# Weight-buffer hand-over around the last output tile of the FFN down projection: deferred hi/lo split of the next weight piece, and fixed three-piece bounds

A Trainium2 kernel in Tile, reviewed for correctness before it was run.

## The reference

~~~python
import math
import jax, jax.numpy as jnp
from jax import lax
import numpy as np
D_MODEL = 1024
BATCH = 1
SEQ = 512
DEPTH = 2
GRID_W = 64
EPS = 1e-6
Q_BLOCK = 128
ROPE_THETA = 10000.0
NEG_INF = -1e30
N_GROUPS = 4
GROUP_WIDTH = D_MODEL // N_GROUPS
MIX_WIDTH = N_GROUPS * GROUP_WIDTH
D_FF = 256 * ((8 * D_MODEL // 3 + 255) // 256)
NA_HEAD_DIM = 64
NA_HEADS = GROUP_WIDTH // NA_HEAD_DIM
NA_KH = 8
NA_KW = 16
MLA_HEADS = 4
MLA_V = GROUP_WIDTH // MLA_HEADS
MLA_NOPE = 64
MLA_ROPE = 32
MLA_Q_RANK = D_MODEL // 4
MLA_KV_RANK = D_MODEL // 8
DIFF_HEADS = 4
DIFF_V = GROUP_WIDTH // DIFF_HEADS
DIFF_QK = DIFF_V // 2
GQA_HEADS = 4
GQA_KV_HEADS = 2
GQA_DIM = GROUP_WIDTH // GQA_HEADS
T5_BUCKETS = 32
T5_MAX_DIST = 128
A_IN = 3 * NA_HEADS * NA_HEAD_DIM
B_IN = MLA_Q_RANK + MLA_KV_RANK + MLA_ROPE
C_IN = 3 * DIFF_HEADS * DIFF_V
D_IN = (GQA_HEADS + 2 * GQA_KV_HEADS) * GQA_DIM
IN_WIDTH = A_IN + B_IN + C_IN + D_IN
IN_SPLITS = [A_IN, A_IN + B_IN, A_IN + B_IN + C_IN]
kernel_name = 'hybrid_parallel_heads_encoder'
def rms_norm(x, g):
    xf = x.astype(jnp.float32)
    y = xf * lax.rsqrt(jnp.mean(xf * xf, axis=-1, keepdims=True) + EPS)
    return (y * g.astype(jnp.float32)).astype(x.dtype)
def swiglu(h, w_gate, w_up, w_down):
    return (jax.nn.silu(h @ w_gate) * (h @ w_up)) @ w_down
def rope_angles(pos, dim):
    inv = jnp.exp(-math.log(ROPE_THETA) * jnp.arange(0, dim, 2, dtype=jnp.float32) / dim)
    return pos.astype(jnp.float32)[:, None] * inv[None, :]
def apply_rope(x, ang):
    half = x.shape[-1] // 2
    xf = x.astype(jnp.float32)
    x1, x2 = xf[..., :half], xf[..., half:]
    cos, sin = jnp.cos(ang), jnp.sin(ang)
    return jnp.concatenate([x1 * cos - x2 * sin, x1 * sin + x2 * cos], axis=-1).astype(x.dtype)
def axial_rope(x, ang_row, ang_col):
    half = x.shape[-1] // 2
    return jnp.concatenate([apply_rope(x[..., :half], ang_row), apply_rope(x[..., half:], ang_col)], axis=-1)
def t5_bucket(rel):
    half = T5_BUCKETS // 2
    max_exact = half // 2
    n = jnp.abs(rel)
    large = max_exact + (jnp.log(jnp.maximum(n, 1).astype(jnp.float32) / max_exact)
                         / math.log(T5_MAX_DIST / max_exact) * (half - max_exact)).astype(jnp.int32)
    large = jnp.minimum(large, half - 1)
    return jnp.where(rel > 0, half, 0) + jnp.where(n < max_exact, n, large)
def sweep_query_blocks(block_fn, *q_arrays):
    b, s = q_arrays[0].shape[:2]
    nb = s // Q_BLOCK
    blocks = tuple(jnp.swapaxes(a.reshape((b, nb, Q_BLOCK) + a.shape[2:]), 0, 1) for a in q_arrays)
    out = lax.map(lambda a: block_fn(*a), (jnp.arange(nb, dtype=jnp.int32),) + blocks)
    out = jnp.swapaxes(out, 0, 1)
    return out.reshape((b, s) + out.shape[3:])
def neighbourhood_attention(q, k, v, rpb):
    b, s, h, d = q.shape
    rows = s // GRID_W
    kh = min(NA_KH, rows)
    n_cb = GRID_W // NA_KW
    kb = 2 * NA_KW
    r = jnp.arange(rows)
    row_idx = jnp.clip(r - kh // 2, 0, rows - kh)[:, None] + jnp.arange(kh)[None, :]
    cb_start = jnp.clip(jnp.arange(n_cb) * NA_KW - NA_KW // 2, 0, GRID_W - kb)
    col_idx = cb_start[:, None] + jnp.arange(kb)[None, :]
    q_col = jnp.arange(GRID_W).reshape(n_cb, NA_KW)
    q_start = jnp.clip(q_col - NA_KW // 2, 0, GRID_W - NA_KW)
    kc = col_idx[:, None, :]
    valid = (kc >= q_start[..., None]) & (kc < q_start[..., None] + NA_KW)
    dr = row_idx - r[:, None] + NA_KH - 1
    dc = jnp.clip(kc - q_col[..., None] + NA_KW - 1, 0, 2 * NA_KW - 2)
    bias = rpb[:, dr[:, :, None, None, None], dc[None, None]]
    bias = jnp.transpose(bias, (1, 3, 4, 0, 2, 5)).astype(jnp.float32)
    qg = q.reshape(b, rows, n_cb, NA_KW, h, d)
    kg = k.reshape(b, rows, GRID_W, h, d)[:, row_idx][:, :, :, col_idx]
    vg = v.reshape(b, rows, GRID_W, h, d)[:, row_idx][:, :, :, col_idx]
    logits = jnp.einsum('brcqhd,brkcjhd->brcqhkj', qg, kg,
                        preferred_element_type=jnp.float32) * (d ** -0.5) + bias
    logits = jnp.where(valid[:, :, None, None, :], logits, NEG_INF)
    p = jax.nn.softmax(logits.reshape(logits.shape[:-2] + (kh * kb,)), axis=-1)
    p = p.reshape(logits.shape).astype(v.dtype)
    out = jnp.einsum('brcqhkj,brkcjhd->brcqhd', p, vg)
    return out.reshape(b, s, h, d)
def dense_attention(q, k, v):
    scale = q.shape[-1] ** -0.5
    def block(i, qb):
        logits = jnp.einsum('bqhd,bkhd->bhqk', qb, k, preferred_element_type=jnp.float32) * scale
        p = jax.nn.softmax(logits, axis=-1).astype(v.dtype)
        return jnp.einsum('bhqk,bkhd->bqhd', p, v)
    return sweep_query_blocks(block, q)
def gqa_attention(q, k, v):
    b, s, hq, d = q.shape
    hkv = k.shape[2]
    qg = q.reshape(b, s, hkv, hq // hkv, d)
    scale = d ** -0.5
    def block(i, qb):
        logits = jnp.einsum('bqngd,bknd->bngqk', qb, k, preferred_element_type=jnp.float32) * scale
        p = jax.nn.softmax(logits, axis=-1).astype(v.dtype)
        return jnp.einsum('bngqk,bknd->bqngd', p, v)
    return sweep_query_blocks(block, qg).reshape(b, s, hq, d)
def diff_attention(q, k, v, lam, t5_table):
    s = q.shape[1]
    scale = q.shape[-1] ** -0.5
    kpos = jnp.arange(s, dtype=jnp.int32)
    def block(i, qb):
        qpos = i * Q_BLOCK + jnp.arange(Q_BLOCK, dtype=jnp.int32)
        bias = t5_table[t5_bucket(kpos[None, :] - qpos[:, None])]
        bias = jnp.transpose(bias, (2, 0, 1)).astype(jnp.float32)
        logits = jnp.einsum('bqhmd,bkhmd->bhmqk', qb, k,
                            preferred_element_type=jnp.float32) * scale + bias[None, :, None]
        p = jax.nn.softmax(logits, axis=-1)
        w = (p[:, :, 0] - lam * p[:, :, 1]).astype(v.dtype)
        return jnp.einsum('bhqk,bkhd->bqhd', w, v)
    return sweep_query_blocks(block, q)
def neighbourhood_mixer(p, q_norm, k_norm, rpb, beta):
    b, s, _ = p.shape
    p = p.reshape(b, s, 3, NA_HEADS, NA_HEAD_DIM)
    q = rms_norm(p[:, :, 0], q_norm)
    k = rms_norm(p[:, :, 1], k_norm)
    y = neighbourhood_attention(q, k, p[:, :, 2], rpb)
    return rms_norm(y.reshape(b, s, GROUP_WIDTH), beta)
def mla_mixer(p, q_lat_norm, w_uq, kv_lat_norm, w_ukv, q_norm, k_norm, beta, ang):
    b, s, _ = p.shape
    c_q, c_kv, k_rope = jnp.split(p, [MLA_Q_RANK, MLA_Q_RANK + MLA_KV_RANK], axis=-1)
    q = (rms_norm(c_q, q_lat_norm) @ w_uq).reshape(b, s, MLA_HEADS, MLA_NOPE + MLA_ROPE)
    kv = (rms_norm(c_kv, kv_lat_norm) @ w_ukv).reshape(b, s, MLA_HEADS, MLA_NOPE + MLA_V)
    k_nope, v = kv[..., :MLA_NOPE], kv[..., MLA_NOPE:]
    k_rope = jnp.broadcast_to(k_rope[:, :, None, :], (b, s, MLA_HEADS, MLA_ROPE))
    k = jnp.concatenate([k_nope, k_rope], axis=-1)
    q = rms_norm(q, q_norm)
    k = rms_norm(k, k_norm)
    q = jnp.concatenate([q[..., :MLA_NOPE], apply_rope(q[..., MLA_NOPE:], ang)], axis=-1)
    k = jnp.concatenate([k[..., :MLA_NOPE], apply_rope(k[..., MLA_NOPE:], ang)], axis=-1)
    y = dense_attention(q, k, v)
    return rms_norm(y.reshape(b, s, GROUP_WIDTH), beta)
def diff_mixer(p, q_norm, k_norm, lam_params, subln, t5_table, lambda_init):
    b, s, _ = p.shape
    pq, pk, pv = jnp.split(p, 3, axis=-1)
    q = rms_norm(pq.reshape(b, s, DIFF_HEADS, 2, DIFF_QK), q_norm)
    k = rms_norm(pk.reshape(b, s, DIFF_HEADS, 2, DIFF_QK), k_norm)
    v = pv.reshape(b, s, DIFF_HEADS, DIFF_V)
    lp = lam_params.astype(jnp.float32)
    lam = jnp.exp(jnp.sum(lp[0] * lp[1])) - jnp.exp(jnp.sum(lp[2] * lp[3])) + lambda_init
    y = diff_attention(q, k, v, lam, t5_table)
    y = rms_norm(y, subln) * (1.0 - lambda_init)
    return y.reshape(b, s, GROUP_WIDTH)
def gqa_mixer(p, q_norm, k_norm, beta, ang_row, ang_col):
    b, s, _ = p.shape
    nq = GQA_HEADS * GQA_DIM
    nk = GQA_KV_HEADS * GQA_DIM
    pq, pk, pv = jnp.split(p, [nq, nq + nk], axis=-1)
    q = rms_norm(pq.reshape(b, s, GQA_HEADS, GQA_DIM), q_norm)
    k = rms_norm(pk.reshape(b, s, GQA_KV_HEADS, GQA_DIM), k_norm)
    v = pv.reshape(b, s, GQA_KV_HEADS, GQA_DIM)
    q = axial_rope(q, ang_row, ang_col)
    k = axial_rope(k, ang_row, ang_col)
    y = gqa_attention(q, k, v)
    return rms_norm(y.reshape(b, s, GROUP_WIDTH), beta)
def diff_lambda_init(layer):
    return 0.8 - 0.6 * math.exp(-0.3 * layer)
def setup_inputs(seed: int = 0) -> dict:
    key = jax.random.key(seed)
    ks = iter(jax.random.split(key, 64))
    L = DEPTH
    def nrm(shape, scale):
        return scale * jax.random.normal(next(ks), shape, jnp.float32)
    def gain(shape):
        return 1.0 + nrm(shape, 0.05)
    return {
        'x': nrm((BATCH, SEQ, D_MODEL), 1.0),
        'ffn1_norm': gain((L, D_MODEL)),
        'ffn1_w_gate': nrm((L, D_MODEL, D_FF), D_MODEL ** -0.5),
        'ffn1_w_up': nrm((L, D_MODEL, D_FF), D_MODEL ** -0.5),
        'ffn1_w_down': nrm((L, D_FF, D_MODEL), D_FF ** -0.5),
        'mix_norm': gain((L, D_MODEL)),
        'w_in': nrm((L, D_MODEL, IN_WIDTH), D_MODEL ** -0.5),
        'na_q_norm': gain((L, NA_HEAD_DIM)),
        'na_k_norm': gain((L, NA_HEAD_DIM)),
        'na_rpb': nrm((L, NA_HEADS, 2 * NA_KH - 1, 2 * NA_KW - 1), 0.1),
        'na_beta': gain((L, GROUP_WIDTH)),
        'mla_q_lat_norm': gain((L, MLA_Q_RANK)),
        'mla_w_uq': nrm((L, MLA_Q_RANK, MLA_HEADS * (MLA_NOPE + MLA_ROPE)), MLA_Q_RANK ** -0.5),
        'mla_kv_lat_norm': gain((L, MLA_KV_RANK)),
        'mla_w_ukv': nrm((L, MLA_KV_RANK, MLA_HEADS * (MLA_NOPE + MLA_V)), MLA_KV_RANK ** -0.5),
        'mla_q_norm': gain((L, MLA_NOPE + MLA_ROPE)),
        'mla_k_norm': gain((L, MLA_NOPE + MLA_ROPE)),
        'mla_beta': gain((L, GROUP_WIDTH)),
        'diff_q_norm': gain((L, DIFF_QK)),
        'diff_k_norm': gain((L, DIFF_QK)),
        'diff_lambda': nrm((L, 4, DIFF_QK), 0.1),
        'diff_subln': gain((L, DIFF_V)),
        'gqa_q_norm': gain((L, GQA_DIM)),
        'gqa_k_norm': gain((L, GQA_DIM)),
        'gqa_beta': gain((L, GROUP_WIDTH)),
        'w_out': nrm((L, MIX_WIDTH, D_MODEL), MIX_WIDTH ** -0.5),
        'ffn2_norm': gain((L, D_MODEL)),
        'ffn2_w_gate': nrm((L, D_MODEL, D_FF), D_MODEL ** -0.5),
        'ffn2_w_up': nrm((L, D_MODEL, D_FF), D_MODEL ** -0.5),
        'ffn2_w_down': nrm((L, D_FF, D_MODEL), D_FF ** -0.5),
        'final_norm': gain((L, D_MODEL)),
        't5_bias': nrm((T5_BUCKETS, DIFF_HEADS), 0.1),
    }
def reference(x, ffn1_norm, ffn1_w_gate, ffn1_w_up, ffn1_w_down, mix_norm, w_in,
              na_q_norm, na_k_norm, na_rpb, na_beta,
              mla_q_lat_norm, mla_w_uq, mla_kv_lat_norm, mla_w_ukv, mla_q_norm, mla_k_norm, mla_beta,
              diff_q_norm, diff_k_norm, diff_lambda, diff_subln,
              gqa_q_norm, gqa_k_norm, gqa_beta, w_out,
              ffn2_norm, ffn2_w_gate, ffn2_w_up, ffn2_w_down, final_norm, t5_bias):
    s = x.shape[1]
    t = jnp.arange(s, dtype=jnp.int32)
    ang_seq = rope_angles(t, MLA_ROPE)[None, :, None, :]
    ang_row = rope_angles(t // GRID_W, GQA_DIM // 2)[None, :, None, :]
    ang_col = rope_angles(t % GRID_W, GQA_DIM // 2)[None, :, None, :]
    for l in range(DEPTH):
        x = x + 0.5 * swiglu(rms_norm(x, ffn1_norm[l]), ffn1_w_gate[l], ffn1_w_up[l], ffn1_w_down[l])
        h = rms_norm(x, mix_norm[l])
        pa, pb, pc, pd = jnp.split(h @ w_in[l], IN_SPLITS, axis=-1)
        ya = neighbourhood_mixer(pa, na_q_norm[l], na_k_norm[l], na_rpb[l], na_beta[l])
        yb = mla_mixer(pb, mla_q_lat_norm[l], mla_w_uq[l], mla_kv_lat_norm[l], mla_w_ukv[l],
                       mla_q_norm[l], mla_k_norm[l], mla_beta[l], ang_seq)
        yc = diff_mixer(pc, diff_q_norm[l], diff_k_norm[l], diff_lambda[l], diff_subln[l],
                        t5_bias, diff_lambda_init(l))
        yd = gqa_mixer(pd, gqa_q_norm[l], gqa_k_norm[l], gqa_beta[l], ang_row, ang_col)
        x = x + jnp.concatenate([ya, yb, yc, yd], axis=-1) @ w_out[l]
        x = x + 0.5 * swiglu(rms_norm(x, ffn2_norm[l]), ffn2_w_gate[l], ffn2_w_up[l], ffn2_w_down[l])
        x = rms_norm(x, final_norm[l])
    return x
_drawn_inputs = setup_inputs
def setup_inputs(seed=0):
    import zlib
    import numpy as np
    out = dict(_drawn_inputs(seed))
    spreads = {}
    factors = {'na_q_norm': 3.239,
     'na_k_norm': 3.154,
     'mla_q_lat_norm': 3.202,
     'mla_q_norm': 3.775,
     'mla_k_norm': 2.972,
     'diff_q_norm': 4.471,
     'diff_k_norm': 3.992,
     'gqa_q_norm': 3.746,
     'gqa_k_norm': 3.017,
     'ffn2_norm': 2.854}
    for name, (base, spread) in spreads.items():
        noise = np.random.default_rng([zlib.crc32(name.encode()), seed]).standard_normal(out[name].shape)
        drawn = base * np.exp(spread * noise) if base else spread * noise
        out[name] = __import__('jax').numpy.asarray(drawn.astype(out[name].dtype))
    for name, factor in factors.items():
        out[name] = (out[name] * factor).astype(out[name].dtype)
    return out
~~~

## The kernel before

This version gave wrong values:

~~~text
output 0 (1, 512, 1024): relative error 1.140e+00 (under 2e-2 is asked for); farthest at (0, 164, 785): -3.6304690837860107 for 2.365579843521118
~~~

Parts that the change does not touch are left out, as marked.

~~~python
import contextlib
import heapq
import math
from contextlib import ExitStack
import numpy as np
import concourse.bass as bass
import concourse.tile as tile
from concourse import mybir
from concourse._compat import with_exitstack
F32 = mybir.dt.float32
F32R = mybir.dt.float32r
I32 = mybir.dt.int32
AF = mybir.ActivationFunctionType
ALU = mybir.AluOpType
AX = mybir.AxisListType
PSUM = bass.MemoryType.PSUM
P = 128
T = 512
NB = 4
D = 1024
KD = D // P
EPS = 1e-6
NEG = -1e30
GRID_W = 64
ROWS = T // GRID_W
BANKS = {"mm": 2, "st": 1, "po": 1, "sc": 2, "tr": 2}
PACE = {"c0": 2.0, "c1": 2.0, "d0": 3.0, "d1": 3.0, "b": 3.0, "a0": 1.0, "a1": 1.0}
G_F1, G_MIX, G_F2, G_FIN = 0, 8, 16, 24
G_NAQ, G_NAK, G_NAB = 32, 33, 34
G_LQ, G_LKV = 36, 38
G_BQN, G_BQR, G_BKN, G_BKR, G_BB = 39, 40, 41, 42, 43
G_CQ, G_CK, G_CS = 45, 46, 47
G_DQ, G_DK, G_DB = 48, 49, 50
NG = 52
K_ID, K_Z64, K_Z32, K_ONE, K_ONE32, K_E64, K_E32 = 0, 128, 160, 208, 240, 272, 272 + 256
NK = K_E32 + 256
class Plan:
    QUEUES = ("vector", "scalar", "gpsimd", "tensor", "sync")
    LATENCY = (0.16, 0.175, 0.11, 0.23, 0.08)
    def __init__(self, tc):
        self.tc, self.ops, self.offset = tc, [], 0
    class Engine:
        def __init__(self, plan, real, q):
            self.plan, self.real, self.q = plan, real, q
        def __getattr__(self, name):
            call, plan = getattr(self.real, name), self.plan
            def later(*a, **kw):
                plan.ops.append((self.q, len(plan.ops) - plan.offset, call, name, a, kw))
            return later
    def engine(self, real):
        nc = self.tc.nc
        return self.Engine(self, real, next(i for i, q in enumerate(self.QUEUES) if getattr(nc, q) is real))
    @contextlib.contextmanager
    def ahead(self, n):
# ... lines 55 to 67 left out
    def operands(a, kw):
        is_ap = lambda v: hasattr(v, "tensor") or hasattr(v, "mls")
        outs = [kw[k] for k in ("out", "accum_out") if k in kw]
        ins = [v for k, v in kw.items() if k not in ("out", "accum_out") and is_ap(v)]
        rest = [v for v in a if is_ap(v)]
        if "out" not in kw:
            outs.append(rest.pop(0))
        return outs, ins + rest
    @staticmethod
    def cost(q, name, outs, ins, kw):
# ... lines 78 to 81 left out
        if q == 0:
            return 0.069 + n / 960.0 * (1.1 if name == "scalar_tensor_tensor" and n > 32 else 1.0)
        if q == 1:
            return (0.05 if psum else 0.093) + n / 1196.0 + 0.093 * (sum(free(ap) == 1 for ap in ins) + ("accum_out" in kw))
# ... lines 86 to 94 left out
    def schedule(queue, rank, costs, before, after):
        left, when, starts = [len(b) for b in before], [0.0] * len(queue), [0.0] * len(queue)
        coming, ready, free = [[] for _ in range(5)], [[] for _ in range(5)], [0.0] * 5
        for i, n in enumerate(left):
            if not n:
                heapq.heappush(coming[queue[i]], (0.0, i))
        for _ in queue:
            t, q = min((free[q] if ready[q] else max(free[q], coming[q][0][0]), q) for q in range(5) if ready[q] or coming[q])
            while coming[q] and coming[q][0][0] <= t:
                i = heapq.heappop(coming[q])[1]
                heapq.heappush(ready[q], (rank[i], i))
# ... lines 106 to 108 left out
            for j, lag in after[i]:
                when[j] = max(when[j], free[q] + lag)
                left[j] -= 1
                if not left[j]:
                    heapq.heappush(coming[queue[j]], (when[j], j))
        return starts
    def issue(self):
        ops, self.ops = self.ops, None
        writes, reads, deps, costs, tails, reads_of, turn = {}, {}, [], [], [], [], {}
        def over(a, b):
            return a[0] < b[1] and b[0] < a[1] and a[2] < b[3] and b[2] < a[3]
        def inside(a, b):
            return b[0] <= a[0] and a[1] <= b[1] and b[2] <= a[2] and a[3] <= b[3]
        for i, (q, _, _, name, a, kw) in enumerate(ops):
            outs, ins = self.operands(a, kw)
# ... lines 124 to 132 left out
            for t, r in wr:
                writes[t] = [e for e in writes.get(t, []) if not inside(e[0], r)] + [(r, i)]
                reads[t] = [e for e in reads.get(t, []) if not inside(e[0], r)]
            if q == 3:
                d |= {turn[wr[0][0]]} if wr[0][0] in turn else set()
# ... lines 138 to 141 left out
        for i, d in enumerate(deps):
            for j in d:
                q = ops[j][0]
                lag = tails[j] + (self.LATENCY[q] if q != ops[i][0] or q < 3 and j in reads_of[i] else 0.0)
                before[i].append((j, lag))
                after[j].append((i, lag))
# ... lines 148 to 152 left out
            starts = self.schedule(queue, [-(t + c) for t, c in zip(back, costs)], costs, before, after)
        order = sorted((t, i) for i, t in enumerate(starts))
        with self.tc.manual_schedule():
            for _, i in order:
                call, a, kw = ops[i][2], *ops[i][4:]
                call(*a, **kw)
@with_exitstack
def tile_encoder(ctx: ExitStack, tc: tile.TileContext, xT, wf, wd, win, wout, wuq, wukv, gains, lamp, rpb, t5,
                 kconst, krope, konehot, kmask, out):
    nc = tc.nc
    L = gains.shape[1]
    NF = wf.shape[2] // 2
    plan = Plan(tc)
    V, S, G, TE, DMA = (plan.engine(e) for e in (nc.vector, nc.scalar, nc.gpsimd, nc.tensor, nc.sync))
    const = ctx.enter_context(tc.tile_pool(name="const", bufs=1))
    xp = ctx.enter_context(tc.tile_pool(name="xp", bufs=1))
    wp = ctx.enter_context(tc.tile_pool(name="wp", bufs=2))
    sm = ctx.enter_context(tc.tile_pool(name="sm", bufs=2))
    ar = ctx.enter_context(tc.tile_pool(name="arena", bufs=1))
    arenas = {F32: ar.tile([P, 18 * T], F32, name="plain", bufs=1), F32R: ar.tile([P, 44 * T], F32R, name="round", bufs=1)}
    dr = ctx.enter_context(tc.tile_pool(name="dr", bufs=1, space=bass.MemoryType.DRAM))
    ps = ctx.enter_context(tc.tile_pool(name="ps", bufs=2, space=PSUM))
    kr = const.tile([P, NK], F32R, name="kr")
    ident_r = kr[:, K_ID:K_ID + P]
    ident = ident_r.bitcast(F32)
    gn = const.tile([P, L, NG], F32, name="gn")
    X = xp.tile([P, KD, T], F32, name="x")
    x = [X[:, k] for k in range(KD)]
    xh = xp.tile([P, KD, T], F32R, name="xh")
    xl = xp.tile([P, KD, T], F32R, name="xl")
    def krs(off, n, rows=P):
        return kr[:rows, off:off + n]
    class Carver:
        def __init__(self, at=0):
            self.at = {F32: at, F32R: 0}
        def __call__(self, n, dt=F32, rows=P):
            at = self.at[dt]
            self.at[dt] += n
            assert self.at[dt] <= arenas[dt].shape[1]
            return arenas[dt][:rows, at:at + n]
    def gcol(l, c, rows=P):
        return gn[:rows, l, c:c + 1]
    class Ring:
        def __init__(self, tiles):
            self.tiles, self.n = tiles, 0
        def take(self):
            self.n += 1
            return self.tiles[(self.n - 1) % len(self.tiles)]
    banks = [ps.tile([P, T], F32, name=f"bank{i}", bufs=1) for i in range(8)]
    rings = {}
    at = 0
    for tag, n in BANKS.items():
        rings[tag] = Ring(banks[at:at + n])
        at += n
    rings["ff"] = Ring(banks[0:6])
    def bank(tag):
        return rings[tag].take()
    def tr_t():
        return bank("tr")
    class Slots(Ring):
        class Slot:
            def __init__(self, tile):
                self.tile, self.left = tile, 0
            def use(self):
                assert self.left > 0
                self.left -= 1
                return self.tile
        def __init__(self, tiles):
            super().__init__([self.Slot(t) for t in tiles])
        def take(self, uses):
            s = super().take()
            assert s.left == 0
            s.left = uses
            return s
        def room(self, n):
            while any(self.tiles[(self.n + i) % len(self.tiles)].left for i in range(n)):
                yield None
    def f(ap):
        return ap.bitcast(F32)
    def sub_lo(lo, src, hi, eng=V):
        eng.tensor_tensor(out=lo, in0=src, in1=f(hi), op=ALU.subtract)
    def split(hi, lo, src, eng=V):
        S.copy(hi, src)
        sub_lo(lo, src, hi, eng)
    def mm3(o, wh, wl, ah, al, first, last):
        TE.matmul(o, wh, ah, start=first, stop=False)
        TE.matmul(o, wh, al, start=False, stop=False)
        TE.matmul(o, wl, ah, start=False, stop=last)
    for tag, n, dt in (("raw", 3, F32), ("whi", 2, F32R), ("wlo", 2, F32R)):
        rings[tag] = Ring([wp.tile([P, 1024], dt, name=f"{tag}{i}", bufs=1) for i in range(n)])
    kb = [0, 8, 15, 22] if NF == 22 else [0, NF]
    def pieces():
        for l in range(L):
            for which in range(2):
                if which:
                    for i in range(20):
                        yield win[l, (0, 1, 2, 3, 4, 5, 6, 8, 9, 7, 10, 11, 12, 13, 14, 15, 16, 17, 18, 19)[i]], 1024, G
                        if i == 13:
                            yield wuq[l], 768, G
                            yield wukv[l], 512, G
                    for d in range(KD):
                        yield wout[l, d, :, 256:1024], 768, V
                    for d in range(0, KD, 4):
                        yield wout[l, d:d + 4, :, 0:256].rearrange("d p c -> p d c"), 1024, V
                for i in range(2 * NF):
                    yield wf[l, which, i], 1024, V
                for d in range(KD):
                    for a, b in zip(kb[:-1], kb[1:]):
                        yield wd[l, which, d, :, a * P:b * P], (b - a) * P, V
    todo, raws, ready = pieces(), [], []
    def fetch():
        piece = next(todo, None)
        if piece is not None:
            src, n, eng = piece
            raw = rings["raw"].take()
            dst = raw[:, :n]
            with plan.ahead(2000):
                DMA.dma_start(dst if len(src.shape) == 2 else dst.rearrange("p (d c) -> p d c", d=src.shape[1]), src)
            raws.append((raw, n, eng))
    def divide(parts=1, into=None):
        if raws:
            raw, n, eng = raws.pop(0)
            hi, lo = into or (rings["whi"].take(), rings["wlo"].take())
            for i in range(parts):
                h = slice(i * n // parts, (i + 1) * n // parts)
                split(hi[:, h], lo[:, h], raw[:, h], eng)
            ready.append((hi, lo))
    def weight(into=None):
        fetch()
        divide(into=into)
        return ready.pop(0)
    def small(n, name, bufs=1):
        key = f"{name}_{n}"
        if key not in rings:
            rings[key] = Ring([sm.tile([P, n], F32, name=f"{key}_{i}", bufs=1) for i in range(bufs)])
        return rings[key].take()
    mhalf = const.tile([P, 4], F32, name="mhalf")
    G.memset(mhalf, -0.5)
    S.activation(small(8, "ux", 1)[:, :1], mhalf[:, :1], AF.Silu)
    def rsqrt(y, z, n):
        if n <= 4:
            G.tensor_tensor(out=y, in0=z, in1=mhalf[:, :n], op=ALU.pow)
            return
        t = small(32, "rt", 2)[:, :n]
        ti = small(32, "ri", 2)[:, :n].bitcast(I32)
        V.tensor_scalar(out=ti, in0=z.bitcast(I32), scalar1=1, scalar2=None, op0=ALU.logical_shift_right)
        V.tensor_scalar(out=y.bitcast(I32), in0=ti, scalar1=-1.0, scalar2=float(0x5F3759DF), op0=ALU.mult, op1=ALU.add)
        for _ in range(3):
            V.tensor_tensor(out=t, in0=z, in1=y, op=ALU.mult)
            V.scalar_tensor_tensor(out=t, in0=t, scalar=-0.5, in1=y, op0=ALU.mult, op1=ALU.mult)
            V.scalar_tensor_tensor(out=y, in0=t, scalar=1.5, in1=y, op0=ALU.add, op1=ALU.mult)
    def rows_of(row, psrow, n):
        S.copy(row[:n], psrow)
        return row
    def to_cols(row, n, col=None, base=None):
        pt = base if base is not None else tr_t()
        c0 = col or 0
        for b in range(NB):
            TE.transpose(pt[:, c0 + b * n:c0 + (b + 1) * n], row[:n, b * P:(b + 1) * P], ident[:n, :n])
        return pt
    def cols_to_rows(hl2, c, n, pr=None):
        pr = pr if pr is not None else tr_t()
        for b in range(NB):
            TE.transpose(pr[:n, b * P:(b + 1) * P], c[:, b * n:(b + 1) * n], ident)
        rh, rl = hl2
        split(rh[:n], rl[:n], pr[:n])
        return rh, rl
    def spread(o, e, n, rh, rl):
        TE.matmul(o, e, rh[:n], start=True, stop=False)
        TE.matmul(o, e, rl[:n], start=False, stop=True)
    t5d = dr.tile([4, P, 1024], F32, name="t5d", tag="t5d")
    NAD = 16 * 4040
    nad = dr.tile([L * 4, NAD], F32, name="nad", tag="nad")
    nab = dr.tile([L, 4, P, 896], F32, name="nab", tag="nab")
    xd = [dr.tile([P, T], F32, name=f"xd{k}", tag=f"xd{k}") for k in range(KD)]
    ones = const.tile([P, 1], F32, name="ones")
    G.memset(ones, 1.0)
    HALF = (slice(0, 256), slice(256, T))
    def parts(k):
        return HALF if k == KD - 1 else (slice(0, T),)
    def squares(acc, last, tmp, scale=None, final=False):
        for k in range(KD):
            t = acc if k == 0 else last if k == KD - 1 else tmp()
            for h in parts(k):
                S.activation(t[:, h], x[k][:, h], AF.Square, scale=1.0 if scale is None else scale(k))
                if 0 < k < KD - 1 or k and not final:
                    V.tensor_tensor(out=acc[:, h], in0=acc[:, h], in1=t[:, h], op=ALU.add)
        return (acc, last) if final else (acc,)
    def token_sums(o, col, tiles, blocks=range(NB)):
        for b in blocks:
            for i, t in enumerate(tiles):
                TE.matmul(o[:, col + b:col + b + 1], t[:, b * P:(b + 1) * P], ones, start=i == 0, stop=i == len(tiles) - 1)
    def token_spread(o, c, blocks=range(NB), at=0):
        n = len(blocks)
        hl2 = small(8, "hl", 2)
        V.tensor_copy(hl2[:, :n].bitcast(F32R), c[:, :n])
        sub_lo(hl2[:, 4:4 + n].bitcast(F32R), c[:, :n], hl2[:, :n].bitcast(F32R))
        for b in blocks:
            for i in (0, 4):
                e = hl2[:, i + b - at:i + b - at + 1].bitcast(F32R)
                TE.matmul(o[:, b * P:(b + 1) * P], e.to_broadcast([P, P]), ident_r, start=i == 0, stop=i == 4)
        return o
    def norm_scale(o, col, name, n=4):
        z = small(4, "z" + name)[:, :n]
        V.tensor_scalar(out=z, in0=o[:, col:col + n], scalar1=1.0 / D, scalar2=EPS, op0=ALU.mult, op1=ALU.add)
        r = small(4, "r" + name)[:, :n]
        rsqrt(r, z, n)
        return r
    def xsplit(gain):
        for k in range(KD):
            for h in parts(k):
                S.activation(xh[:, k, h], x[k][:, h], AF.Copy, scale=gain(k))
                V.scalar_tensor_tensor(out=xl[:, k, h], in0=x[k][:, h], scalar=gain(k), in1=f(xh[:, k, h]), op0=ALU.mult, op1=ALU.subtract)
    def norm_tiles(c):
        return Ring([c(T), c(T)]), c(T), c(T)
    def ffn(l, which, prev=None, side=(), start=None):
        gc = G_F1 if which == 0 else G_F2
        side = iter(side)
        c = Carver()
        ah, al = zip(*[(c(T, F32R), c(T, F32R)) for _ in range(NF)])
        sqs, acc, last = norm_tiles(c)
        R1, ts, R = c(T), Ring([c(T), c(T)]), c(T)
        if prev is None:
            xsplit(lambda k: gcol(l, gc + k))
        else:
            gg = small(8, "gg")
            V.tensor_tensor(out=gg, in0=gn[:, prev, G_FIN:G_FIN + 8], in1=gn[:, l, gc:gc + 8], op=ALU.mult)
            xsplit(lambda k: gg[:, k:k + 1])
        def gate_up(i):
            out_ = []
            for j in range(2):
                hi, lo = weight()
                o = bank("ff")
                for k in range(KD):
                    mm3(o, hi[:, k * P:(k + 1) * P], lo[:, k * P:(k + 1) * P], xh[:, k], xl[:, k], k == 0, k == KD - 1)
                out_.append(o)
            return out_
        early = [gate_up(i) for i in range(2)]
        if start is not None:
            start()
        pc = tr_t()
        token_sums(pc, 0, squares(acc, last, sqs.take))
        if prev is None:
            r = norm_scale(pc, 0, "")
        else:
            token_sums(pc, 4, squares(c(T), c(T), sqs.take, lambda k: gcol(prev, G_FIN + k)))
            r1 = norm_scale(pc, 0, "1")
            z2 = small(4, "z2")
            V.tensor_tensor(out=z2, in0=r1, in1=r1, op=ALU.mult)
            V.tensor_tensor(out=z2, in0=pc[:, 4:8], in1=z2, op=ALU.mult)
            r2 = norm_scale(z2, 0, "2")
            r = small(4, "r")
            V.tensor_tensor(out=r, in0=r1, in1=r2, op=ALU.mult)
            S.copy(R1, token_spread(tr_t(), r1))
        S.copy(R, token_spread(tr_t(), r))
        if prev is not None:
            for k in range(KD):
                V.scalar_tensor_tensor(out=x[k], in0=x[k], scalar=gcol(prev, G_FIN + k), in1=R1, op0=ALU.mult, op1=ALU.mult)
        for i in range(NF):
            pgu = early[i] if i < len(early) else gate_up(i)
            t = ts.take()
            V.tensor_tensor(out=t, in0=pgu[0], in1=R, op=ALU.mult)
            S.activation(t, t, AF.Silu)
            V.tensor_tensor(out=t, in0=t, in1=pgu[1], op=ALU.mult)
            split(ah[i], al[i], t)
            next(side, None)
        for _ in side:
            pass
        for d in range(KD):
            def products(o, h, ks, w):
                for k in ks:
                    c = (k - ks[0]) * P
                    mm3(o[:, h], w[0][:, c:c + P], w[1][:, c:c + P], ah[k][:, h], al[k][:, h], k == 0, k == NF - 1)
            pieces_of_k = [range(a, b) for a, b in zip(kb[:-1], kb[1:])]
            if d < KD - 1:
                o = bank("ff")
                for ks in pieces_of_k:
                    products(o, slice(0, T), ks, weight())
            else:
                spare = [t[:, KD - 2:].rearrange("p a b -> p (a b)") for t in (xh, xl)]
                ws = [weight(spare if i == len(pieces_of_k) - 2 else None) for i in range(len(pieces_of_k))]
            for h in parts(d):
                if d == KD - 1:
                    o = bank("ff")
                    for ks, w in zip(pieces_of_k, ws):
                        products(o, h, ks, w)
                t = ts.take()
                V.scalar_tensor_tensor(out=t[:, h], in0=o[:, h], scalar=0.5, in1=R[:, h], op0=ALU.mult, op1=ALU.mult)
                V.tensor_tensor(out=x[d][:, h], in0=x[d][:, h], in1=t[:, h], op=ALU.add)
    def final_out(l):
        sqs, acc, last = norm_tiles(Carver())
        pc, o = tr_t(), tr_t()
        tiles = squares(acc, last, sqs.take, final=True)
        def half(i, h):
            bs = (2 * i, 2 * i + 1)
            token_sums(pc, 0, tiles, bs)
            token_spread(o, norm_scale(pc, 2 * i, str(1 + i), 2), bs, 2 * i)
            for k in range(0, KD, 2):
                for j in (k, k + 1):
                    V.scalar_tensor_tensor(out=x[j][:, h], in0=x[j][:, h], scalar=gcol(l, G_FIN + j), in1=o[:, h], op0=ALU.mult, op1=ALU.mult)
                DMA.dma_start(out[:, k:k + 2, h], X[:, k:k + 2, h])
        with plan.ahead(400):
            half(0, HALF[0])
        half(1, HALF[1])
    def tables(c):
        oh = mask = c(1024)
        big = Ring([c(1024), c(1024)]).take
        tt, rp = c(4, rows=32), c(248, rows=L * 32)
        t2, braw = c(63 * 8, rows=L * 32).rearrange("p (a b) -> p a b", b=8), c(384)
        DMA.dma_start(oh[:32], konehot)
        DMA.dma_start(tt, t5)
        G.memset(t2, 0.0)
        for rq in range(8):
            DMA.dma_start(rp[rq::8], rpb.rearrange("l h c -> (l h) c")[:, 31 * (7 - rq):31 * (15 - rq)])
        yield
        tv = big()
        for c in range(2):
            o = tr_t()
            TE.matmul(o[:4], tt, oh[:32, c * T:(c + 1) * T], start=True, stop=True)
            S.mul(tv[:4, c * T:(c + 1) * T], o[:4], -1.0)
        yield
        DMA.dma_start(t5d, tv[:4].unsqueeze(1).to_broadcast([4, P, 1024]))
        G.tensor_copy(t2[:, 16:47, :], rp.rearrange("p (a b) -> p b a", a=8))
        yield
        t2v = t2.rearrange("p c k -> p (c k)")
        for i in range(4 * L):
            dst = bass.AP(tensor=nad.tensor, offset=nad.offset + i * NAD, ap=[[504, 8], [4040, 16], [1, 504]])
            DMA.dma_start(dst, t2v[8 * i:8 * i + 8].unsqueeze(1).to_broadcast([8, 16, 504]))
            if i % 4 == 3:
                yield
        DMA.dma_start(mask[:, :896], kmask)
        yield
        for i in range(4 * L):
            DMA.dma_start(braw, bass.AP(tensor=nad.tensor, offset=nad.offset + i * NAD + 120, ap=[[504, P], [1, 384]]))
            yield
            bias = big()
            for lo, n, c in ((0, 256, 128), (256, 384, 0), (640, 256, 0)):
                G.tensor_tensor(out=bias[:, lo:lo + n], in0=mask[:, lo:lo + n], in1=braw[:, c:c + n], op=ALU.subtract)
            DMA.dma_start(nab[i // 4, i % 4], bias[:, :896])
    def mix(l):
        def shaped(ap, shape):
            return ap if len(shape) == 1 else ap.rearrange("p (a b) -> p a b", a=shape[0])
        c = Carver()
        mr = {}
        for tag, n in (("sq", 3), ("hs", 1), ("hk", 1)):
            mr[tag] = Ring([c(T) for _ in range(n)])
        mr["bias"] = Ring([c(1024) for _ in range(2)])
        mr["S"], mr["qf"] = (Ring([c(T) for _ in range(4)]) for _ in range(2))
        mr["sqh"], mr["sql"] = (Ring([c(T, F32R) for _ in range(2)]) for _ in range(2))
        srow, rowh, rowl = c(T, rows=16), c(T, F32R, 16), c(T, F32R, 16)
        mr["hl4"] = Ring([shaped(c(4 * T, F32R), (4, T)) for _ in range(2)])
        mr["hl"] = Ring([t[:, i:i + 2] for t in mr["hl4"].tiles for i in (0, 2)])
        stacks = Slots([shaped(c(2 * T, F32R), (2, T)) for _ in range(8)])
        vslots = Slots([c(1024, F32R).rearrange("p (b h c) -> p b h c", b=NB, h=2) for _ in range(3)])
        mr["pth"], mr["ptl"] = (Ring([shaped(c(1024, F32R), (4, 256)) for _ in range(2)]) for _ in range(2))
        def ring(tag):
            return mr[tag].take()
        def colmajor(ap):
            return ap.rearrange("p (c r) -> p c r", r=ROWS)
        def rowmajor(ap):
            return ap.rearrange("p (r c) -> p c r", r=ROWS)
        lam_init = 0.8 - 0.6 * math.exp(-0.3 * l)
        for k in range(KD):
            DMA.dma_start(xd[k], x[k])
        xsplit(lambda k: gcol(l, G_MIX + k))
        sq = squares(ring("hk"), ring("hs"), lambda: ring("sq"))
        pc = tr_t()
        token_sums(pc, 0, sq)
        sc = [ring("S") for _ in sq]
        for a, b in zip(sc, sq):
            S.copy(colmajor(a), rowmajor(b))
        token_sums(pc, 4, sc)
        ux = small(8, "ux", 1)
        V.tensor_scalar(out=ux, in0=pc[:, :8], scalar1=1.0 / D, scalar2=EPS, op0=ALU.mult, op1=ALU.add)
        rx = small(8, "rx", 1)
        rsqrt(rx, ux, 8)
        ue = small(8, "ue", 1)
        V.tensor_scalar(out=ue, in0=ux, scalar1=EPS, scalar2=None, op0=ALU.mult)
        RX = x[7]
# ... lines 532 to 545 left out
        def proj(tag="mm"):
            hi, lo = weight()
            o = bank(tag)
            for k in range(KD):
                mm3(o, hi[:, k * P:(k + 1) * P], lo[:, k * P:(k + 1) * P], xh[:, k], xl[:, k], k == 0, k == KD - 1)
                if k % 2 and k < KD - 1:
                    yield 1.3
            return o
# ... lines 554 to 559 left out
        def sums(stat, n, sel, sq, first, last):
            TE.matmul(stat[:n], sel, sq[0], start=first, stop=False)
            TE.matmul(stat[:n], sel, sq[1], start=False, stop=last)
        def z64(j, n):
            return krs(K_Z64 + 16 - 2 * j, n)
# ... lines 565 to 594 left out
        def key_pair(t, i, uses):
# ... lines 596 to 598 left out
            return s
        def value_tile(o, scales, uses, perm=False):
            yield from vslots.room(1)
            slot = vslots.take(uses)
# ... lines 603 to 616 left out
        class Group:
# ... lines 618 to 623 left out
            def head(self, h, o):
                if self.ys[h // 2] is None:
                    self.ys[h // 2] = ring("qf") if self.g == 0 else x[2 * (self.g - 1) + 1 + h // 2]
                t = ring("hs")
# ... lines 628 to 630 left out
            def finish(self, beta, sub):
# ... lines 632 to 636 left out
                F = small(16, "F")
# ... lines 638 to 669 left out
        def out_proj():
            for d in range(KD):
                hi, lo = weight()
                o = bank("mm")
                for i, k in enumerate((4, 5, 6, 7, 2, 3)):
# ... lines 675 to 681 left out
        def out_proj_a():
            for d in range(KD):
                if d % 4 == 0:
                    hi, lo = weight()
                o = bank("ff")
                for k in range(2):
# ... lines 688 to 699 left out
        def pv(o, vt, hh, pth, ptl, half, kts):
            n = 0
            for i, kt in enumerate(kts):
                for m in (pth, ptl):
                    n += 1
                    TE.matmul(o[:, half * 256:half * 256 + 256], vt[:, kt, hh], m[:, i], start=n == 1, stop=n == 2 * len(kts))
        def rank_z(pc, nb, scale, eps4, name):
            n = NB * nb
# ... lines 708 to 713 left out
        def normed(t, sel, n, rh, rl, gain=None):
            o = bank("st")
            spread(o, sel, n, rh, rl)
            if gain is None:
                V.tensor_tensor(out=t, in0=t, in1=o, op=ALU.mult)
            else:
# ... lines 720 to 754 left out
        class Head:
# ... lines 756 to 758 left out
            def bias(self):
                if self.b is None:
                    self.b = self.mk(self.h)
                return self.b
        class Step:
            def __init__(self, hd, i):
                self.hd, self.i, self.half, self.ib = hd, i, i // 2, i % 2
            n = 4 * P
            kb, nk = 0, 4
            def trans(self):
                hd = self.hd
# ... lines 770 to 773 left out
                self.pt = hd.pt
                transpose_p(pth[:, self.kb:self.kb + self.nk], ptl[:, self.kb:self.kb + self.nk], self.p, self.ib * P, self.nk)
            def clear(self):
                pass
            def values(self):
                hd = self.hd
                if self.ib == 1:
                    if hd.po is None:
                        hd.po = bank("po")
                    vt, hh = hd.v()
# ... lines 784 to 786 left out
        class StepC(Step):
# ... lines 788 to 790 left out
            def score(self):
# ... lines 792 to 794 left out
                for m in range(2):
                    o = bank("sc")
                    s = st[2 * hh + m]
                    TE.matmul(o, s.use()[:, 0, i * P:(i + 1) * P], s.use()[:, 1], start=True, stop=True)
                    self.o.append(o)
            def soft(self):
# ... lines 801 to 840 left out
        def proj_d(p, keep):
# ... lines 842 to 846 left out
            for j, g in enumerate(tiles):
                o = yield from proj()
                t = ring("qf")
                S.activation(t, o, AF.Copy, scale=gcol(l, g))
                sums(stat, nq, z64(j, nq), square_split(o), j == 0, j == len(tiles) - 1)
                qk.append(t)
            r = rank_z(cols(stat, nq), nq, 1.0 / 64, ue[:, 0:4], "d")
# ... lines 854 to 888 left out
        def proj_b():
# ... lines 890 to 892 left out
            for j in range(3):
                o = yield from proj()
                lat.append(scaled_hl(o, gcol(l, G_LQ + j)))
                sel = krs(K_ONE + 16, 3) if j < 2 else krs(K_ONE + 15, 3)
                sums(stat, 3, sel, square_split(o), j == 0, False)
            o = yield from proj()
            krp = x[0]
            S.activation(krp, o, AF.Copy, scale=gcol(l, G_BKR))
            sums(stat, 3, krs(K_ONE32 + 14, 3), square_split(o), False, True)
            pc = cols(stat, 3)
            st3 = pc[:, :12].rearrange("p (b h) -> p h b", b=NB)
# ... lines 904 to 909 left out
            RKV = ring("hk")
            S.copy(RKV, token_spread(tr_t(), rkv))
            do_rope(krp, tab)
            stat = bank("st")
            uqh, uql = weight()
            qf = []
            for j in (0, 1, 2):
                o = bank("mm")
                for k in range(2):
                    c = k * 384 + j * P
                    mm3(o, uqh[:, c:c + P], uql[:, c:c + P], lat[k][0], lat[k][1], k == 0, k == 1)
                sums(stat, 8, z64(j, 8) if j < 2 else z32(0, 8), square_split(o), j == 0, False)
                t = ring("qf")
                S.activation(t, o, AF.Copy, scale=gcol(l, G_BQN if j < 2 else G_BQR))
                qf.append(t)
                yield 1.3
            ukh, ukl = weight()
            do_rope(qf[2], tab)
            qr = hl(qf[2])
# ... lines 929 to 933 left out
            for j in range(2):
                o = bank("mm")
                mm3(o, ukh[:, j * P:(j + 1) * P], ukl[:, j * P:(j + 1) * P], lat[2][0], lat[2][1], True, True)
                t = ring("qf")
                S.activation(t, o, AF.Copy, scale=gcol(l, G_BKN))
                sums(stat, 8, z64(j + 2, 8), square_split(o), False, j == 1)
                kn.append(t)
                yield 0.7
# ... lines 942 to 962 left out
            for j in range(2):
                o = bank("mm")
                c = (2 + j) * P
                mm3(o, ukh[:, c:c + P], ukl[:, c:c + P], lat[2][0], lat[2][1], True, True)
                vs.append((yield from value_tile(o, RKV, 4)))
                yield 0.7
# ... lines 969 to 971 left out
            for j in range(2):
                normed(kn[j], e64(j, 8), 8, rh, rl)
            ks = []
            for j in range(2):
                yield from stacks.room(2)
                ks.append(mla_pairs(hl(kn[j]), j, krr))
            return qs, ks, vs, scales
        def steps_b(G_, p, get):
            for hh in range(2):
# ... lines 981 to 988 left out
        def proj_a(p):
# ... lines 990 to 1001 left out
            for j in range(2):
# ... lines 1003 to 1006 left out
                else:
                    kk = [key_pair(t, i, 8) for i in range(2)]
            vs = yield from value_tile((yield from proj()), RX, 4, True)
            return q, kk, vs
        def a_bias(h):
# ... lines 1012 to 1014 left out
        class StepA(Step):
            def __init__(self, hd, i, get, hh):
# ... lines 1017 to 1020 left out
                self.n = self.nk * P
                self.kb = self.k0 - self.half
                self.off = (0, 256, 256, 640)[i]
            def clear(self):
# ... lines 1025 to 1055 left out
        class Filler:
# ... lines 1057 to 1068 left out
            def run(self, amount):
                self.credit += amount
                while self.credit > 0 and self.items:
                    c = self.one()
                    if c is None:
                        break
                    self.credit -= c
                self.credit = min(self.credit, 0.0)
            def until(self, name):
                while name not in done:
                    assert self.one() is not None, name
        fill = Filler()
        def call(fn, *a):
# ... lines 1082 to 1088 left out
        ]
        ends = {15: (C, [gcs, gcs], True), 31: (Dg, [gcol(l, G_DB), gcol(l, G_DB + 1)], False),
                47: (B, [gcol(l, G_BB), gcol(l, G_BB + 1)], False), 63: (A, [gcol(l, G_NAB), gcol(l, G_NAB + 1)], False)}
        for name, gen in (("c0", proj_c(0, "sc")), ("c1", proj_c(1)), ("d0", proj_d(0, keep)), ("d1", proj_d(1, keep)), ("b", proj_b()),
                          ("a0", proj_a(0)), ("a1", proj_a(1))):
            fill.add(name, gen)
        flat = [(u, st) for u, sts in units for st in sts]
        n = len(flat)
        urgent = []
        def begin(k):
# ... lines 1099 to 1104 left out
        for k in range(n + 1):
# ... lines 1106 to 1116 left out
            for it in list(urgent):
                more = next(it[1], "end")
                if more == "end":
                    urgent.remove(it)
                    if it[0] is not A:
                        fill.add("commit", call(it[0].commit))
                    if it[0] is B:
                        fill.add("out", out_proj())
            if k < n:
# ... lines 1126 to 1132 left out
    with plan.ahead(2000):
        DMA.dma_start(gn, gains)
        for k in range(KD):
            DMA.dma_start(x[k], xT[:, k])
            if k in (0, 4):
                fetch()
    divide(2)
    for l in range(L):
        if l == 0:
# ... lines 1142 to 1196 left out
def _layout(inputs):
    g = {k: np.asarray(v) for k, v in inputs.items()}
    L = g["w_in"].shape[0]
# ... lines 1200 to 1240 left out
def _program(arrays):
    import concourse.bacc as _bacc
    nc = _bacc.Bacc("TRN2", target_bir_lowering=False, num_devices=1)
    args = [nc.dram_tensor(f"in_{n}_dram", a.shape, mybir.dt.from_np(a.dtype), kind="ExternalInput").ap() for n, a in arrays.items()]
    args.append(nc.dram_tensor("out_0_dram", (P, KD, T), F32, kind="ExternalOutput").ap())
# ... lines 1246 to 1256 left out
~~~

## The change

The last output tile of the down projection is computed in two token halves, so that the next stage can start on the first half early. All three of its weight pieces must therefore stay resident over both halves: two sit in the hi/lo ring and one in the retired tail of `xh`/`xl`. The third `weight` call now returns its piece without splitting the following one. That split is issued later, once the second half has consumed the first piece, and the piece bounds are written as `[0, 8, 15, NF]`.

~~~diff
--- before.py
+++ after.py
@@ -239,9 +239,9 @@
         TE.matmul(o, wh, al, start=False, stop=False)
         TE.matmul(o, wl, ah, start=False, stop=last)
     for tag, n, dt in (("raw", 3, F32), ("whi", 2, F32R), ("wlo", 2, F32R)):
         rings[tag] = Ring([wp.tile([P, 1024], dt, name=f"{tag}{i}", bufs=1) for i in range(n)])
-    kb = [0, 8, 15, 22] if NF == 22 else [0, NF]
+    kb = [0, 8, 15, NF]
     def pieces():
         for l in range(L):
             for which in range(2):
                 if which:
@@ -276,11 +276,12 @@
             for i in range(parts):
                 h = slice(i * n // parts, (i + 1) * n // parts)
                 split(hi[:, h], lo[:, h], raw[:, h], eng)
             ready.append((hi, lo))
-    def weight(into=None):
+    def weight(into=None, later=False):
         fetch()
-        divide(into=into)
+        if not later:
+            divide(into=into)
         return ready.pop(0)
     def small(n, name, bufs=1):
         key = f"{name}_{n}"
         if key not in rings:
@@ -429,14 +430,16 @@
                 for ks in pieces_of_k:
                     products(o, slice(0, T), ks, weight())
             else:
                 spare = [t[:, KD - 2:].rearrange("p a b -> p (a b)") for t in (xh, xl)]
-                ws = [weight(spare if i == len(pieces_of_k) - 2 else None) for i in range(len(pieces_of_k))]
+                ws = [weight(), weight(into=spare), weight(later=True)]
             for h in parts(d):
                 if d == KD - 1:
                     o = bank("ff")
                     for ks, w in zip(pieces_of_k, ws):
                         products(o, h, ks, w)
+                        if ks[0] == 0 and h is HALF[1]:
+                            divide()
                 t = ts.take()
                 V.scalar_tensor_tensor(out=t[:, h], in0=o[:, h], scalar=0.5, in1=R[:, h], op0=ALU.mult, op1=ALU.mult)
                 V.tensor_tensor(out=x[d][:, h], in0=x[d][:, h], in1=t[:, h], op=ALU.add)
     def final_out(l):
~~~

## The check

The check is the build for the chip, then a run in the instruction-level simulator with its race detector on. The run must end, and the outputs must be finite and agree with the reference within bounds. The ways it can end:

A. it passes
B. a data race: two accesses to the same memory (SBUF, PSUM or DRAM) that nothing orders, a PSUM bank conflict among them
C. a semaphore race: a wait that different increments can meet, or an increment or clear that is not ordered with a wait and can change what the wait sees
D. deadlock or hang: instructions wait on each other for ever, whether the build finds the cycle, the simulator stops, or the run times out
E. NaN or inf turns up in an output or on the way
F. wrong values: finite, but they differ from the reference by more than the check allows
G. a read of memory that was never written or still holds another tile's data, or an access out of bounds
H. the build refuses the kernel: no space, an operand or instruction that the hardware rules do not allow, or a check of the builder such as low-precision accumulation
I. the chip stops the program with an error

## The review, before the run

**What was wrong before.** In steady state `weight()` call j fetches piece j+2, divides piece j+1 and returns piece j. The two `fetch()` calls and the `divide(2)` before the layer loop set this up. Name the last tile's pieces p0, p1, p2, with p0 already in ring slot A.
- The old list put p1 in B and p2 in `spare`. Its third call then divided p3 into A.
- That write was traced before any `products` read of p0, and `Plan` builds its dependencies from trace order, so the matmuls read p3 as p0.
- Three of the four FFNs were hit; the last has no p3. Eight of 22 k-tiles of `x[7]` were wrong. Sharp softmaxes and a large `ffn2_norm` can carry that to an error near 1.

**The new sequence.**
- `weight()` divides p1 into B and returns p0 in A.
- `weight(into=spare)` divides p2 into `spare` and returns p1.
- `weight(later=True)` fetches p4, divides nothing and pops p2. `ready` is then empty and `raws` holds p3 and p4.
- `divide()` fires when `ks[0] == 0 and h is HALF[1]`, after the last read of A. `whi` and `wlo` have advanced equally, so p3 takes A.
- `ready` holds p3 and `raws` holds p4, which is steady state again. The next stage's first `weight()` divides p4 into B, whose p1 reads are already traced.

**Does the condition fire exactly once?** `parts(KD - 1)` returns `HALF` itself, so `is` compares the same slice object. `range(0, 8)[0]` is 0 and the other pieces start at 8 and 15. The line is inside `if d == KD - 1`. It fires once per FFN. No `weight()` call lies between the deferred call and this one, so `ready.pop(0)` never meets an empty list.

**Raw ring, three slots.** At most two undivided pieces are outstanding. The deferred call loads p4 into p1's old slot, which was divided two calls earlier. The following fetch loads p5 into p2's slot, divided one call after p1. No undivided raw tile is overwritten.

**End of stream.** In the last FFN the second call divides the last piece into `spare`. The third pops it, and the extra `divide()` finds `raws` empty and does nothing.

**`spare`.** `xh[:, 6:]` and `xl[:, 6:]` give 1024 columns each; p2 uses 896, and `products` reads up to 6·128+128 = 896, so nothing unwritten is read. All `gate_up` reads of `xh`/`xl` are traced before the down loop. The next writer is the following `xsplit`, traced after the last product. This view already existed and built.

**Bounds.** D_FF is 2816, so NF is 22 and `kb` is still `[0, 8, 15, 22]`. Both `pieces()` and `pieces_of_k` use it, and three `ws` entries match three ranges. A smaller NF would break, but the reference has only this one.

**PSUM.** Each half takes its own `bank("ff")`. The Trainium skill's PSUM page says a starting matmul clears the written-bits of the whole 2 KiB bank, and separate banks are used. The inserted `divide()` issues only ScalarE and VectorE or GpSimd work on SBUF, so it does not disturb the open accumulation group.

**Ordering and deadlock.** The deferred split has a write-after-read edge on the p0 products through the region tracking. The issued order follows a graph whose edges all point back in trace order, so it has no cycle. Tile still places the semaphores, and no tile or tag is added, so space is unchanged.

**Numerics.** The three-product hi/lo scheme is untouched.

**Least trusted place.** The region arithmetic in the omitted part of `Plan` must see the flattened `spare` view as overlapping `xh[:, 6]` and `xh[:, 7]`. A miss there would give wrong values. A second, independent fault hidden by the old error is the other risk.

Chances: A 0.88, B 0.015, C 0.005, D 0.015, E 0.01, F 0.05, G 0.01, H 0.01, I 0.005.
Forecast: A

## The result

The version passed the check.

## Why

**The hand-over of slot A decides the result.** In the earlier version the list comprehension ran all three `weight` calls before any `products` call of the last tile. Its third call went through `divide(into=into)` with `into` as None and split p3, the first piece of the following stage, into the ring slot that held p0. `Plan` derives dependencies from the order in which the code appends operations, so the matmuls meant for p0 were ordered after that write and read p3. Everything was properly ordered, so the fault showed as finite wrong numbers, at a relative error of 1.140e+00.

In the new version the third call is `weight(later=True)`, which skips the split. The split is traced at `if ks[0] == 0 and h is HALF[1]:`, after `products(o, h, ks, w)` has read p0 for the second half, so its write to A follows the last read of p0.

The kernel before is the same code without the change, and `[0, 8, 15, NF]` equals the old bounds at NF = 22. The failure and the pass together therefore point to the deferral.

**The place of the `divide()` is exact.** None of these slips was run:
- Tied to `HALF[0]`, the split would put p3 over p0 before tokens 256 to 511 are computed, leaving `x[7]` wrong in that half.
- Without the test on `h`, p3 would do that and a second split would put p4 over p1 before the second half reads p1.
- Left out altogether, `ready` would stay one piece short. The next FFN's `weight(later=True)` would then pop from an empty list while the kernel is traced.

**The queue counts return to steady state.** After the deferred call `ready` is empty and `raws` holds p3 and p4. After `divide()`, `ready` holds p3 and `raws` holds p4. Both hi and lo rings advance once for p3, so p3 takes A and p4 later takes B.

**Three raw slots are enough.** The deferred call loads p4 into p1's slot, whose split was traced in the first of the three calls. The next fetch loads p5 into p2's slot, whose split was traced in the second. p3 keeps its own slot until its split.

**`spare` is free and wide enough.** It is the last two k-tiles of `xh` and `xl`, 1024 columns, and p2 fills and reads 896. All `gate_up` reads precede it in trace order, and the following `xsplit` comes after the last product.

**The PSUM groups stay apart.** `o = bank("ff")` is called once per half, so the second half's starting matmul does not clear the written-bits of the first half's bank.

**What the evidence does not settle.** The passing run's error is not printed, so the margin under 2e-2 is unknown. That the overwrite struck only the first three FFNs before follows from the piece stream; no run isolates them. The test `over` is printed, but the arithmetic that gives it the regions of the flattened `spare` view and of `xh[:, k]` lies in lines left out; the pass supports it only indirectly. The effect on speed is not shown.

## On a chip

No chip run is shown. The code leaves semaphore placement to Tile, and a simulator pass with the race detector on supports the ordering, but the numerical margin on silicon stays open. The Trainium skill's page "ScalarE: Activation LUTs" says activation results come from piecewise cubics with errors of up to 165 ULP measured for `exp`, and nothing shown says how closely the simulator follows those tables or the fp32r rounding of the hi/lo split.

## The review in hindsight

The forecast was right. The deciding step was to name the pieces p0 to p3 and replay `fetch`, `divide` and `pop` call by call, first on the old code and then on the new. That replay explained the earlier wrong values, and it showed that `ready` and `raws` come back to one piece each after the deferred `divide()`. Checking that `parts(KD - 1)` returns `HALF` itself closed the question of whether the `is` test could miss.

One side remark is too broad: "A smaller NF would break". With bounds `[0, 8, 15, NF]`, values from 16 to 21 would still give three non-empty pieces. At 15 or below the third range is empty or the bounds run backwards. At 24 or more the last piece exceeds the 1024-column buffer, which the remark does not mention. None of this matters at NF = 22.

The remark that sharp softmaxes and a large `ffn2_norm` carry the old fault to an error near 1 was offered as plausible and was not worked out. The forecast did not rest on it.

## What to carry to other kernels

When a consumer is changed to keep several pieces of a rotating buffer alive at once, replay the prefetch queue by hand and find which slot the next look-ahead write takes. In a framework that derives order from trace order, a write traced too early can be fully synchronised and still give wrong values, so the symptom can be a finite error with no race reported. When a look-ahead step is deferred, check that it is traced once, after the last read of its slot, and that the queue lengths return to their steady values before the next stage.
